# A change to a kernel

A Trainium2 kernel in Tile. Each change is traced through the code before it is run; then its result is given, and at the end why.

## The inputs

From the reference program:

~~~python
D_MODEL = 1024
BATCH = 1
SEQ = 256
DEPTH = 2
MEM_LEN = 256
LRU_WIDTH = D_MODEL // 2
LRU_BLOCKS = 8
LRU_BLOCK_DIM = LRU_WIDTH // LRU_BLOCKS
LRU_CONV = 4
LRU_C = 8.0
NSA_HEADS = 8
NSA_KV_HEADS = 2
HEAD_DIM = 64
CMP_LEN = 32
CMP_STRIDE = 16
CMP_HIDDEN = 128
SEL_BLOCK = 64
SEL_TOP = 16
WINDOW = 512
NSA_QBLOCK = 64
ROPE_THETA = 500000.0
ROT_DIM = HEAD_DIM // 4
SC_WIDTH = D_MODEL
SC_CONV = 3
XA_HEADS = 4
XA_HEAD_DIM = D_MODEL // XA_HEADS
N_GROUPS = 4
EXPERTS_PER_GROUP = 4
N_EXPERTS = N_GROUPS * EXPERTS_PER_GROUP
TOP_K = 2
D_EXPERT = D_MODEL // 2
EPS = 1e-6
NEG = -1e30
FORCE = 1e9
N_EVEN = (DEPTH + 1) // 2
N_ODD = DEPTH // 2
MIX_WIDTH = LRU_WIDTH + NSA_HEADS * HEAD_DIM
EVEN_SPLITS = (LRU_WIDTH, LRU_WIDTH, NSA_HEADS * HEAD_DIM) + (NSA_KV_HEADS * HEAD_DIM,) * 6 + (NSA_HEADS * 3,)
EVEN_PROJ = int(sum(EVEN_SPLITS))
EVEN_OFFSETS = tuple(int(o) for o in np.cumsum(EVEN_SPLITS)[:-1])
kernel_name = 'hybrid_rglru_nsa_shortconv_hmoe'
~~~

The reference program's inputs, by name, type and shape:

~~~text
x: float32 [1, 256, 1024]
mem: float32 [1, 256, 1024]
positions: int32 [1, 256]
norm_mix: float32 [2, 1024]
norm_xattn: float32 [2, 1024]
norm_mem: float32 [2, 1024]
norm_ffn: float32 [2, 1024]
norm_final: float32 [1024]
even_w_in: float32 [1, 1024, 2328]
even_w_out: float32 [1, 1024, 1024]
lru_conv_w: float32 [1, 4, 512]
lru_conv_b: float32 [1, 512]
lru_w_r: float32 [1, 8, 64, 64]
lru_b_r: float32 [1, 512]
lru_w_i: float32 [1, 8, 64, 64]
lru_b_i: float32 [1, 512]
lru_lambda: float32 [1, 512]
nsa_cmp_pos_k: float32 [1, 32, 64]
nsa_cmp_w1_k: float32 [1, 2048, 128]
nsa_cmp_w2_k: float32 [1, 128, 64]
nsa_cmp_pos_v: float32 [1, 32, 64]
nsa_cmp_w1_v: float32 [1, 2048, 128]
nsa_cmp_w2_v: float32 [1, 128, 64]
odd_w_in: float32 [1, 1024, 3072]
odd_conv_w: float32 [1, 3, 1024]
odd_w_out: float32 [1, 1024, 1024]
xa_wq: float32 [2, 1024, 1024]
xa_wk: float32 [2, 1024, 1024]
xa_wv: float32 [2, 1024, 1024]
xa_wo: float32 [2, 1024, 1024]
moe_w_group: float32 [2, 1024, 4]
moe_b_group: float32 [2, 4]
moe_w_expert: float32 [2, 1024, 16]
moe_b_expert: float32 [2, 16]
moe_w_gate: float32 [2, 16, 1024, 512]
moe_w_up: float32 [2, 16, 1024, 512]
moe_w_down: float32 [2, 16, 512, 1024]
~~~

## The kernel

This version passes the check below. Parts that the changes do not touch are left out, as marked.

~~~python
from contextlib import ExitStack, nullcontext
import numpy as np
import concourse.bass as bass
import concourse.tile as tile
from concourse import mybir
from concourse._compat import with_exitstack
F32 = mybir.dt.float32
F32R = mybir.dt.float32r
BF16 = mybir.dt.bfloat16
F16 = mybir.dt.float16
I32 = mybir.dt.int32
AF = mybir.ActivationFunctionType
ALU = mybir.AluOpType
AX = mybir.AxisListType
PSUM = bass.MemoryType.PSUM
D = 1024
T = 256
TT = 2
J = 8
NEG = -1e30
EPS = 1e-6
NE = 16
DE = 512
CAP = 64
NX = 7
SCALE = 1024.0
BREAK = 4
ROWS_PAIRS = 6
C_GELU = 0.7978845608028654
A_GELU = 0.044715
def bits(v, n):
    m, e = np.frexp(v)
    return float(np.ldexp(np.floor(np.ldexp(m, n)), int(e) - n))
def pieces(v, n, count):
    out = []
    for _ in range(count - 1):
        p = bits(v, n)
        out.append(p)
        v -= p
    out.append(float(np.float32(v)))
    return out
TWO_PI = pieces(6.283185307179586476925286766559, 10, 5)
INV_FREQ = [float(v) for v in (500000.0 ** (-np.arange(8) / 8.0)).astype(np.float32)]
@with_exitstack
def hybrid_trunk_kernel(ctx: ExitStack, tc: tile.TileContext, x, mem, positions, norm_mix, norm_xattn,
# ... lines 46 to 51 left out
    V, S, P, G = nc.vector, nc.scalar, nc.tensor, nc.gpsimd
    const = ctx.enter_context(tc.tile_pool(name="const", bufs=1))
    act8 = ctx.enter_context(tc.tile_pool(name="act8", bufs=4))
    kvp = ctx.enter_context(tc.tile_pool(name="kvp", bufs=1))
    spl = ctx.enter_context(tc.tile_pool(name="spl", bufs=3))
    sm = ctx.enter_context(tc.tile_pool(name="sm", bufs=2))
    wpool = ctx.enter_context(tc.tile_pool(name="wpool", bufs=6))
    psum = {t: ctx.enter_context(tc.tile_pool(name="ps" + t, bufs=n, space=PSUM))
            for t, n in (("A", 3), ("B", 2), ("C", 2), ("O", 1))}
    mctx = ExitStack()
    mix = mctx.enter_context(tc.tile_pool(name="mix", bufs=1))
    def bank(tag, name="ps"):
        return psum[tag].tile([128, 512], F32, tag=tag, name=name + tag)
    def busy(w, src, n, pinned=False):
        ps = bank("O", "busy")
        for _ in range(n):
            (mm if pinned else P.matmul)(ps[:, 0:src.free_size()], w, src, start=True, stop=True)
    def b8(name, dt=F32):
        return act8.tile([128, 2048], dt, tag="b8", name=name)
    def x8(shape, name, dt=F32):
        return extra.tile(shape, dt, tag="x", name=name)
    def first(n=4000):
        return tc.high_priority(offset=n)
    def mm(out, w, src, **how):
        tc.keep_in_program_order(P.matmul(out, w, src, **how))
    def behind(ins, other):
        tc.add_manual_dep(ins.ins, other.ins.name,
                          mybir.DependencyInfo(mybir.DependencyClass.NoSync, mybir.DependencyReason.DATA))
    def turn(out, src):
        tc.keep_in_program_order(P.transpose(out, src, ident))
    ones_b = const.tile([128, 128], BF16, name="ones_b")
    V.memset(ones_b, 1.0)
    busy(ones_b, ones_b[:, None, :].to_broadcast([128, 4, 128]), 16)
    h = const.tile([128, TT, D], F32, name="h")
    for tt in range(TT):
        nc.sync.dma_start(h[:, tt, :], x[0, tt * 128:(tt + 1) * 128, :])
    jp = mix.tile([128, 128], I32, name="jp")
    G.iota(jp, pattern=[[1, 128]], base=0, channel_multiplier=-1)
    ident = const.tile([128, 128], F32, name="ident")
    V.tensor_scalar(ident, jp, 0.0, None, op0=ALU.is_equal)
    ident_b = const.tile([128, 128], BF16, name="ident_b")
    V.tensor_copy(ident_b, ident)
    caus_b = mix.tile([128, 128], BF16, name="caus_b")
    V.tensor_scalar(caus_b, jp, 0.0, NEG, op0=ALU.is_gt, op1=ALU.mult)
    upper_b = const.tile([128, 128], BF16, name="upper_b")
    V.tensor_scalar(upper_b, jp, 0.0, None, op0=ALU.is_gt)
    iota64 = const.tile([128, CAP], F32, name="iota64")
    G.iota(iota64, pattern=[[1, CAP]], base=1, channel_multiplier=0, allow_small_or_imprecise_dtypes=True)
    earlier = const.tile([128, 4, 4], F32, name="earlier")
    G.iota(earlier, pattern=[[1, 4], [-1, 4]], base=0, channel_multiplier=0, allow_small_or_imprecise_dtypes=True)
    V.tensor_scalar(earlier, earlier, 0.0, None, op0=ALU.is_gt)
    cm_i = mix.tile([128, TT, 15], F32, name="cm_i")
    G.iota(cm_i, pattern=[[128, TT], [-16, 15]], base=-31, channel_multiplier=1,
           allow_small_or_imprecise_dtypes=True)
    cm01 = mix.tile([128, TT, 15], F32, name="cm01")
    V.tensor_scalar(cm01, cm_i, 0.0, None, op0=ALU.is_ge)
    cmneg = mix.tile([128, TT, 15], F32, name="cmneg")
    V.tensor_scalar(cmneg, cm_i, 0.0, NEG, op0=ALU.is_lt, op1=ALU.mult)
    four_id = const.tile([128, 32], F32, name="four_id")
# ... lines 111 to 113 left out
    mhalf = const.tile([128, 2], F32, name="mhalf")
    V.memset(mhalf, -0.5)
    side = const.tile([128, 2], F32, name="side")
    G.iota(side, pattern=[[127, 2]], base=-63, channel_multiplier=1, allow_small_or_imprecise_dtypes=True)
    V.tensor_scalar(side[:, 0:1], side[:, 0:1], 0.0, None, op0=ALU.is_le)
    V.tensor_scalar(side[:, 1:2], side[:, 1:2], 127.0, None, op0=ALU.is_gt)
    pnum = const.tile([128, 1], F32, name="pnum")
    G.iota(pnum, pattern=[[0, 1]], base=0, channel_multiplier=1, allow_small_or_imprecise_dtypes=True)
    dram = ctx.enter_context(tc.tile_pool(name="rows_of", bufs=1, space=bass.MemoryType.DRAM))
    Yd = [dram.tile([2 * T, D], F32, name=f"yd{l}") for l in range(2)]
    def clear_rows():
        z = mix.tile([128, D], F32, name="zero", tag="Pu", bufs=2)
        G.memset(z, 0.0)
        for l in range(2):
            for c in range(4):
                nc.gpsimd.dma_start(Yd[l][c * 128:(c + 1) * 128, :], z)
    gains = {}
    def load_gain(nm, src, l):
        t = const.tile([128, J], F32, name=f"{nm}{l}")
        nc.sync.dma_start(t, src[l].rearrange("(p j) -> p j", j=J))
        gains[nm, l] = t
    rows = mix.tile([104, 128], F32, name="rows")
# ... lines 136 to 150 left out
    def load_router(l, mp):
        t = mp.tile([128, J, 32], F32, name=f"wr{l}", tag="s2", bufs=3)
# ... lines 153 to 156 left out
        b = const.tile([128, 20], F32, name=f"rb{l}")
# ... lines 158 to 163 left out
    def square_sum(src, acc, eng, junk=None):
        if junk is None:
            junk = spl.tile([128, 512], BF16, name="junk" + eng, tag="hi" if eng == "S" else "lo")
        if eng == "S":
            S.activation(junk, src, AF.Square, accum_out=acc)
        else:
            V.scalar_tensor_tensor(junk, src, 1.0, src, op0=ALU.mult, op1=ALU.mult, accum_out=acc)
    def sumsq(src, engs="SV"):
        ss = sm.tile([128, 2, TT], F32, name="ss")
        for tt in range(TT):
            for half in range(2):
                square_sum(src[:, tt, half * 512:(half + 1) * 512], ss[:, half, tt:tt + 1], engs[half])
        return ss
    ss_of_h = []
    def h_add(tt, half, ps, ss=None):
        hs = h[:, tt, half * 512:(half + 1) * 512]
        V.tensor_add(hs, hs, ps)
        if ss is not None:
            square_sum(hs, ss[:, half, tt:tt + 1], "S", ps)
    def new_ss():
        ss = sm.tile([128, 2, TT], F32, name="ss2")
        ss_of_h.append(ss)
        return ss
    def rstd_of(ss, tt=None, rs=None, after=None):
        ms = sm.tile([128, TT], F32, name="ms")
        if rs is None:
            rs = sm.tile([128, TT], F32, name="rs")
        c = slice(0, TT) if tt is None else slice(tt, tt + 1)
        total = V.tensor_add(ms[:, c], ss[:, 0, c], ss[:, 1, c])
        if after is not None:
            behind(total, after)
        V.tensor_scalar(ms[:, c], ms[:, c], 1.0 / D, EPS, op0=ALU.mult, op1=ALU.add)
        G.tensor_tensor(rs[:, c], ms[:, c], mhalf[:, c], op=ALU.pow)
        return rs
    def halves(t):
        return [t[:, tt, :] for tt in range(TT)]
# ... lines 200 to 218 left out
    def wtile(shape, name="w"):
        return wpool.tile(shape, F32, tag="w", name=name)
    def load_cols(w2d, c0, n, jlo, jn):
        t = wtile([128, jn, n])
        nc.sync.dma_start(t, w2d.rearrange("(p j) n -> p j n", j=J)[:, jlo:jlo + jn, c0:c0 + n])
        return t
    def load_blk(w2d, c0, n, klo, kn):
        t = wtile([128, kn, n])
        nc.sync.dma_start(t, w2d.rearrange("(k p) n -> p k n", p=128)[:, klo:klo + kn, c0:c0 + n])
        return t
    def split(t):
        a, n = t.shape[1], t.shape[2]
        hi = spl.tile([128, a, n], F32R, tag="hi", name="hi")
        lo = spl.tile([128, a, n], F32R, tag="lo", name="lo")
        S.copy(hi, t)
        V.tensor_sub(lo, t, hi.bitcast(F32))
        return hi, lo
    def unit_splits(t):
        if isinstance(t, list):
            return t
        n = t.shape[2]
        per = 1024 // n
        out = []
        for s0 in range(0, t.shape[1], per):
            hi, lo = split(t[:, s0:s0 + per, :])
            out += [(hi[:, jj], lo[:, jj]) for jj in range(per)]
        return out
    def proj_T(loads, xh, xl, ps):
        for load, k0 in loads:
            parts = unit_splits(load())
            for tt in range(TT):
                sl = slice(tt * 128, (tt + 1) * 128)
                for jj, (hi, lo) in enumerate(parts):
                    k = k0 + jj
                    P.matmul(ps[tt], xh[:, k, sl], hi, start=(k == 0), stop=False)
                    P.matmul(ps[tt], xh[:, k, sl], lo, start=False, stop=False)
                    P.matmul(ps[tt], xl[:, k, sl], hi, start=False, stop=(k == J - 1))
            yield
    def proj_F(loads, xh, xl, ps):
        for load, k0 in loads:
# ... lines 259 to 262 left out
            for js in groups:
                for b in range(nf // 2):
                    for low in range(2):
                        for f in (2 * b, 2 * b + 1):
                            o, fs = ps[b][:, f % 2, :], slice(f * 128, (f + 1) * 128)
                            for jj in js:
                                (hi, lo), k = parts[jj], k0 + jj
                                if low:
                                    P.matmul(o, lo[:, fs], xh[:, k, :], start=False, stop=(k == J - 1),
                                             skip_group_check=True)
                                else:
                                    P.matmul(o, hi[:, fs], xh[:, k, :], start=(k == 0 and f % 2 == 0), stop=False,
                                             skip_group_check=True)
                                    P.matmul(o, hi[:, fs], xl[:, k, :], start=False, stop=False,
                                             skip_group_check=True)
            yield
    def col_loads(w2d, c0, n=512):
        if n == 256:
            return [(lambda: load_cols(w2d, c0, n, 0, 8), 0)]
        return [(lambda j0=j0: load_cols(w2d, c0, n, j0, 4), j0) for j0 in (0, 4)]
    def blk_loads(w2d, c0):
        return [(lambda k0=k0: load_blk(w2d, c0, 512, k0, 4), k0) for k0 in (0, 4)]
    def gen_F(w2d, c0, n, xh, xl, use, loads=None):
        ps = [bank("A", "F").rearrange("p (f t) -> p f t", f=2) for _ in range(n // 256)]
        for last, _ in enumerate(proj_F(loads or col_loads(w2d, c0, n), xh, xl, ps)):
            if last == (0 if n == 256 else 1):
                for i, b in enumerate(ps):
                    use(i, b)
            yield
    def gen_T(loads, xh, xl, use):
        ps = [bank("A", "T") for _ in range(TT)]
        for last, _ in enumerate(proj_T(loads, xh, xl, ps)):
            if last == 1:
                for tt in range(TT):
                    use(tt, ps[tt])
            yield
    def run(gen, n=10 ** 6):
        for _ in range(n):
            if next(gen, 0) == 0:
                return
    kv_tiles = {}
    rs_mem = const.tile([128, TT], F32, name="rs_mem")
    def gen_kv(l):
        m = kvp.tile([128, 2048], F32, tag="VM", name=f"mem{l}").rearrange("p (t d) -> p t d", t=TT)
# ... lines 307 to 312 left out
        KT = kvp.tile([128, J, T], F32, tag="KT", name="KT")
        for half in range(2):
            def use(i, b):
                S.copy(KT[:, half * 4 + 2 * i:half * 4 + 2 * i + 2, :], b)
            yield from gen_F(xa_wk[l], half * 512, 512, mh, ml, use)
        VM = kvp.tile([128, TT, D], F32, tag="VM", name="VM")
        kv_tiles[l] = KT, VM
        for half in range(2):
            def use(tt, b):
                S.copy(VM[:, tt, half * 512:(half + 1) * 512], b)
            yield from gen_T(col_loads(xa_wv[l], half * 512), mh, ml, use)
    def out_proj(loads_of, xh, xl, first_half_done=None):
        ss = new_ss()
        for half in range(2):
            def use(tt, b):
                if half and tt and first_half_done:
                    first_half_done()
                h_add(tt, half, b, ss)
            run(gen_T(loads_of(half), xh, xl, use))
    def cross_attn(l, kv, n_before, n_mid, first_half_done):
# ... lines 333 to 337 left out
            def use(i, b):
                S.copy(qT[:, half * 4 + 2 * i:half * 4 + 2 * i + 2, :], b)
            run(gen_F(xa_wq[l], half * 512, 512, xh, xl, use))
        run(kv, n_mid)
        KT, VM = kv_tiles[l]
        Pt = x8([128, TT, 4, T], "Pt")
        PT = x8([128, 2, 4, T], "PT")
        scale = 1.0 / 16.0
        units = [(tt, hp) for tt in range(TT) for hp in range(2)]
        sco = {}
        def score(u):
            tt, hp = units[u]
            s = sco[u] = bank("B", "s").rearrange("p (h m) -> p h m", h=2)
            for hh in range(2):
                hd = 2 * hp + hh
                for k in range(2):
                    P.matmul(s[:, hh, :], qT[:, 2 * hd + k, tt * 128:(tt + 1) * 128], KT[:, 2 * hd + k, :],
                             start=(k == 0), stop=(k == 1))
        with first():
            score(0)
            score(1)
            for u, (tt, hp) in enumerate(units):
                s = sco.pop(u)
                mx = sm.tile([128, 2], F32, name="xmx")
                V.tensor_reduce(mx, s, axis=AX.X, op=ALU.max)
                nm = sm.tile([128, 2], F32, name="xnm")
                V.tensor_scalar(nm, mx, -scale, None, op0=ALU.mult)
                su = sm.tile([128, 2], F32, name="xsu")
                for hh in range(2):
                    S.activation(Pt[:, tt, 2 * hp + hh, :], s[:, hh, :], AF.Exp, bias=nm[:, hh:hh + 1],
                                 scale=scale, accum_out=su[:, hh:hh + 1])
                rc = sm.tile([128, 2], F32, name="xrc")
                V.reciprocal(rc, su)
                for hh in range(2):
                    pv = Pt[:, tt, 2 * hp + hh, :]
                    V.tensor_scalar(pv, pv, rc[:, hh:hh + 1], None, op0=ALU.mult)
                if u + 2 < len(units):
                    score(u + 2)
                pt = bank("C", "t").rearrange("p (m h t) -> p m h t", m=2, h=2)
                for hh in range(2):
                    for m in range(2):
                        P.transpose(pt[:, m, hh, :], Pt[:, tt, 2 * hp + hh, m * 128:(m + 1) * 128], ident)
                S.copy(PT[:, :, 2 * hp:2 * hp + 2, tt * 128:(tt + 1) * 128], pt)
        oh = b8("oh", F32R).rearrange("p (f t) -> p f t", f=J)
        ol = b8("ol", F32R).rearrange("p (f t) -> p f t", f=J)
# ... lines 383 to 392 left out
    def route(mp, l, lp, rs, meanwhile):
        def small(name, *shape):
            return sm.tile([128] + list(shape), F32, name=name, bufs=1)
        NG = 5 * TT
# ... lines 397 to 401 left out
        scratch = mp.tile([128, 512], F32, name="scratch", tag="s2", bufs=3)
        above, ties = (scratch[:, i * 160:(i + 1) * 160].rearrange("p (g e f) -> p g e f", e=4, f=4) for i in (0, 1))
        V.tensor_tensor(ties, a, b, op=ALU.is_equal)
        V.tensor_mul(ties, ties, earlier[:, None, :, :].to_broadcast([128, NG, 4, 4]))
        V.tensor_tensor(above, a, b, op=ALU.is_gt)
        V.tensor_add(above, above, ties)
        rank = small("rank", NG, 4)
        V.tensor_reduce(rank, above, axis=AX.X, op=ALU.add)
# ... lines 410 to 412 left out
        def experts(x):
            return x.rearrange("p (t g) e -> p t g e", t=TT)[:, :, 1:5, :]
        def group_of(x):
            return x.rearrange("p (t g) e -> p t g e", t=TT)[:, :, 0, :]
        shape = [128, TT, 4, 4]
        gsel = group_of(one)[:, :, :, None].to_broadcast(shape)
        selb = sm.tile([128, TT, NE], BF16, name="selb", bufs=1)
        V.tensor_tensor(selb.rearrange("p t (g e) -> p t g e", g=4), experts(s12), gsel, op=ALU.mult)
        cps = bank("C", "cnt")[:, 0:48].rearrange("p (a e) -> p a e", a=3)
        P.matmul(cps[:, 0, :], upper_b, selb[:, 0, :], start=True, stop=True)
        P.matmul(cps[:, 1, :], ones_b, selb[:, 0, :], start=True, stop=False)
        P.matmul(cps[:, 1, :], upper_b, selb[:, 1, :], start=False, stop=True)
        P.matmul(cps[:, 2, :], ones_b, selb[:, 0, :], start=True, stop=False)
        P.matmul(cps[:, 2, :], ones_b, selb[:, 1, :], start=False, stop=True)
        meanwhile()
        posm = small("posm", TT, NE)
        V.scalar_tensor_tensor(posm, cps[:, 0:2, :], 1.0, selb, op0=ALU.add, op1=ALU.mult)
        over = sm.tile([128, 1], I32, name="over", bufs=1)
        vals = sm.tile([128, TT, NE, 5], BF16, name="vals", bufs=1)
        posm2 = sm.tile([128, TT, NE], F32, name="posm2", bufs=1)
        def rest(after):
            m1, m2 = small("m1", NG), small("m2", NG)
            behind(V.tensor_reduce(m1, lo, axis=AX.X, op=ALU.max), after)
            two, gx = small("two", NG, 4), small("gx", TT, 4)
            G.tensor_sub(two, s12, one)
            t5 = m1.rearrange("p (t g) -> p t g", t=TT)
            G.tensor_sub(gx, group_of(lo), t5[:, :, 0:1].to_broadcast([128, TT, 4]))
            S.activation(gx, gx, AF.Exp)
            second = small("second", NG, 4)
            G.tensor_mul(second, two, lo)
            behind(V.tensor_reduce(m2, second, axis=AX.X, op=ALU.add), after)
            gs = small("gs", TT)
            V.tensor_reduce(gs, gx, axis=AX.X, op=ALU.add)
            V.reciprocal(gs, gs)
            G.tensor_sub(m2, m2, m1)
            S.activation(m2, m2, AF.Exp)
            wa, wb = small("wa", NG), small("wb", NG)
            V.tensor_scalar(wa, m2, 1.0, None, op0=ALU.add)
            V.reciprocal(wa, wa)
            w5 = wa.rearrange("p (t g) -> p t g", t=TT)
            G.tensor_mul(w5, w5, gs[:, :, None].to_broadcast([128, TT, 5]))
            G.tensor_mul(wb, wa, m2)
            first_w = small("second", NG, 4)
            G.tensor_mul(first_w, one, wa[:, :, None].to_broadcast([128, NG, 4]))
            G.tensor_mul(two, two, wb[:, :, None].to_broadcast([128, NG, 4]))
            G.tensor_add(two, two, first_w)
            gate = small("gate", TT, NE)
            G.tensor_tensor(gate.rearrange("p t (g e) -> p t g e", g=4), experts(two), gsel, op=ALU.mult)
            left = small("left", TT, NE)
            G.tensor_copy(vals[:, :, :, 0], gate)
            G.tensor_sub(left, gate, vals[:, :, :, 0])
            G.tensor_copy(vals[:, :, :, 1], left)
            G.tensor_sub(vals[:, :, :, 2], left, vals[:, :, :, 1])
            G.tensor_copy(vals[:, :, :, 3], pnum[:, :, None].to_broadcast([128, TT, NE]))
            for tt in range(TT):
                G.tensor_scalar(vals[:, tt, :, 4].rearrange("p (g e) -> p g e", g=4), rank[:, tt * 5 + 1:tt * 5 + 5, :],
                                2.0, float(tt - 8), op0=ALU.mult, op1=ALU.add)
            G.tensor_copy(posm2, posm)
            cmax = small("cmax", 1)
            behind(V.tensor_reduce(cmax, cps[:, 2, :], axis=AX.X, op=ALU.max), after)
            V.tensor_scalar(over, cmax, float(-CAP), None, op0=ALU.add)
        return vals, posm, posm2, over, rest
    def dispatch(mp, l, xs, vals, posm, e0, n, by_rows, x_tag="XgT", late=None):
        Pm = mp.tile([128, TT, n, CAP], F16, name="Pm", tag="s2", bufs=3)
# ... lines 477 to 479 left out
        N = n * CAP
        Xg = [mp.tile([128, J, 128], F32, name="XgT", tag=x_tag) for _ in range(n // 2)]
        per = 512 // N
        def gather(lo, hi):
# ... lines 484 to 489 left out
            for j0, parts in steps:
                for jj in range(per):
                    for tt, part in parts:
                        mm(banks[j0][:, jj, :], xs[part][:, tt, :, j0 + jj], Pm[:, tt].rearrange("p e s -> p (e s)"),
                           start=(jj == 0 and (tt, part) == order[0]), stop=((tt, part) == order[-1]),
                           skip_group_check=True)
            for pi in range(n // 2):
                for j in range(lo, hi):
# ... lines 498 to 501 left out
                        out_ = V.tensor_scalar(Xg[pi][:, j, :], src, g, None, op0=ALU.mult)
            if late:
                late[1](out_)
        pairs = [[X] for X in Xg]
        def rest():
            for pi in range(n // 2):
                ps = bank("C", "pt")
                vp = ps[:, 0:10]
                hot = [Pm[:, tt, 2 * pi:2 * pi + 2, :].rearrange("p e s -> p (e s)") for tt in range(TT)]
                for tt in range(TT):
                    mm(vp, hot[tt], vals[:, tt, e0 + 2 * pi:e0 + 2 * pi + 2, :].rearrange("p e c -> p (e c)"),
                       start=(tt == 0), stop=(tt == TT - 1))
                v2 = sm.tile([128, 2, 5], F32, name="v2")
                V.tensor_tensor(v2, vp.rearrange("p (e c) -> p e c", e=2),
                                side[:, :, None].to_broadcast([128, 2, 5]), op=ALU.mult)
                V.tensor_add(v2[:, 0, :], v2[:, 0, :], v2[:, 1, :])
                gsl = sm.tile([128, 1], F32, name="gslr", tag="gsl" + x_tag, bufs=3 if x_tag == "XgT" else 1)
                V.tensor_reduce(gsl, v2[:, 0, 0:3], axis=AX.X, op=ALU.add)
                if by_rows:
                    row = sm.tile([128, 2], I32, name="row", tag="row" + x_tag, bufs=3 if x_tag == "XgT" else 1)
                    V.scalar_tensor_tensor(v2[:, 1, 0:1], v2[:, 0, 4:5], 128.0, v2[:, 0, 3:4], op0=ALU.mult, op1=ALU.add)
                    if x_tag == "XgT":
                        V.tensor_scalar(row[:, 0:1], v2[:, 1, 0:1], 1024.0, None, op0=ALU.add)
                    else:
                        for nh in range(2):
                            V.tensor_scalar(row[:, nh:nh + 1], v2[:, 1, 0:1], 2.0, 2048.0 + nh, op0=ALU.mult, op1=ALU.add)
                    pairs[pi] += [row, gsl]
                    continue
                for tt in range(TT):
                    mm(ps[:, 256 + tt * 128:256 + (tt + 1) * 128], hot[tt], ident_b, start=True, stop=True)
                PT = mp.tile([128, T], F32R, name="PT", tag="XgO")
                V.tensor_copy(PT, ps[:, 256:512])
                pairs[pi] += [PT, gsl]
        gather(0, J)
        return pairs, rest
    DOWN = [(0, D, j, 1) for j in range(4)]
    DOWN_EACH = [(0, D, j, 2) for j in (0, 2)]
    DOWN_LAST = [(c0, 512, j, 2) for c0 in (0, 512) for j in (0, 2)]
    DOWN_ROWS = [(c0, 512, j, 1) for c0 in (0, 512) for j in range(4)]
    def way_of(n):
        return (2, DOWN) if n == 0 else (2, DOWN_LAST) if n == NE // 2 - 1 else (4, DOWN_EACH)
    def pair_chunks(l, e0, step, down):
        parts = []
        for w3 in (moe_w_gate[l], moe_w_up[l]):
            parts.append([((step, DE, False), w3[e0:e0 + 2].rearrange("e (p j) f -> p e j f", j=J)[:, :, j0:j0 + step, :])
                          for j0 in range(0, J, step)])
        w3 = moe_w_down[l][e0:e0 + 2].rearrange("e (p j) n -> p e j n", j=4)
        parts.append([((jn, cn, cn < D), w3[:, :, j0:j0 + jn, c0:c0 + cn]) for c0, cn, j0, jn in down])
        return parts
    def chunks_in_turn(l):
        for e in range(0, NE, 2):
            yield from sum(pair_chunks(l, e, 1, DOWN_ROWS), [])
    def chunks_ahead(l):
        down = []
        for n in range(NE // 2):
            gate, up, next_down = pair_chunks(l, 2 * n, *way_of(n))
            yield from down + gate + up if n == BREAK else gate + down + up
            down = next_down
        yield from down
    class Stream:
        def __init__(self, chunks, ring, held=2):
            self.chunks, self.ring, self.n, self.free, self.ready, self.sizes = list(chunks), ring, 0, len(ring), [], []
            self.place, self.end = 0, len(self.chunks) - held
            self.fill()
        def release(self):
            self.end = len(self.chunks)
            self.fill()
        def load(self):
            self.free += self.sizes.pop(0)
            self.fill()
        def fill(self):
            while self.n < self.end:
                (rows_, cols, half_rows), src = self.chunks[self.n]
                size = 2 if rows_ * cols == 2048 else 1
                if size > self.free:
                    return
                self.n += 1
                self.free -= size
                self.sizes.append(size)
                self.ready.append(self.each(rows_, cols, src) if size == 2 else self.both(rows_, cols, src, half_rows))
        def slot(self):
            self.place += 1
            return self.ring[(self.place - 1) % len(self.ring)]
        def each(self, rows_, cols, src):
            out = []
            for i in range(2):
                slot = self.slot()
                n = rows_ // len(slot)
                tiles = []
                for part, (pool, tag) in enumerate(slot):
                    t = pool.tile([128, n, cols], F32, tag=tag, name="we")
                    nc.sync.dma_start(t, src[:, i, part * n:(part + 1) * n, :])
                    tiles.append(t)
                out.append((n, tiles))
            return lambda i, jj: out[i][1][jj // out[i][0]][:, jj % out[i][0]]
        def both(self, rows_, cols, src, half_rows):
            slot = self.slot()
            if len(slot) == 1:
                (pool, tag), = slot
                t = pool.tile([128, 2, rows_, cols], F32, tag=tag, name="we")
# ... lines 602 to 608 left out
            for i, (pool, tag) in enumerate(slot):
                t = pool.tile([128, rows_, cols], F32, tag=tag, name="we")
# ... lines 611 to 613 left out
        def take(self):
            return self.ready.pop(0)
    class Direct:
        def __init__(self, chunks, pool):
            self.chunks, self.pool = chunks, pool
        def take(self):
            _, src = next(self.chunks)
            out = []
            for i in range(2):
                t = self.pool.tile([128, 1, 512], F32, tag="s2", name="wov", bufs=3)
                G.dma_start(t, src[:, i])
                out.append(t)
            return lambda i, jj: out[i][:, jj]
        def load(self):
            pass
    def expert_pair(mp, l, stream, pair, step, cuts, by_rows, ss=None, rest=None, start=False, hold=False):
        XgT = pair[0]
        acc = {}
        for nm in "gu":
            acc[nm] = bank("A", "e" + nm)
            for j0 in range(0, J, step):
                with first() if rest and start else nullcontext():
                    ws = stream.take()
                    for jj in range(step):
                        j = j0 + jj
                        for i in range(2):
                            mm(acc[nm][i * 64:(i + 1) * 64, :], XgT[:, j, i * 64:(i + 1) * 64], ws(i, jj),
                               start=(j == 0), stop=(j == J - 1))
                    stream.load()
                    if rest and nm == ("u" if start else "g") and j0 + step == J // 2:
                        rest()
                        rest = None
                if j0 + step in ((J // 2, J) if nm == "g" else (J // 2, J - step) if ss is not None else ()):
                    yield
        PT, gsl = pair[1:]
        hs = mp.tile([128, DE], F32, name="hs", tag="s2", bufs=3)
        S.activation(hs, acc["g"], AF.Tanh, scale=0.5)
        V.scalar_tensor_tensor(hs, hs, 1.0, acc["g"], op0=ALU.add, op1=ALU.mult)
        V.scalar_tensor_tensor(hs, hs, 0.5, acc["u"], op0=ALU.mult, op1=ALU.mult)
        yield
        hp = bank("C", "h").rearrange("p (j s) -> p j s", j=4)
        h4 = hs.rearrange("p (f j) -> p f j", j=4)
        for j in range(4):
            turn(hp[:, j, :], h4[:, :, j])
        hT = mp.tile([128, 4, 128], F32, name="hT", tag="s2", bufs=3)
        S.copy(hT, hp)
        yield
        py = [bank("B", "ey") for _ in range(2)] if cuts is DOWN_ROWS else [bank("A", "ey"), bank("O", "ey")]
        def down(nh, j, i, w):
            mm(py[nh][i * 64:(i + 1) * 64, :], hT[:, j, i * 64:(i + 1) * 64], w, start=(j == 0), stop=(j == 3))
        def back_by_rows(nh):
            if cuts is DOWN_ROWS:
                y = mp.tile([128, 512], F32, name="yo", tag="s2", bufs=3)
                S.activation(y, py[nh], AF.Copy, scale=gsl)
                G.indirect_dma_start(out=Yd[l].rearrange("r (h n) -> (r h) n", h=2),
                                     out_offset=bass.IndirectOffsetOnAxis(ap=PT[:, nh:nh + 1], axis=0), in_=y,
                                     in_offset=None, bounds_check=4 * T - 1, oob_is_err=False)
                return
            if nh == 0:
                rows_.append(mp.tile([128, D], F32, name="y", bufs=1))
                S.activation(rows_[0][:, 0:512], py[nh], AF.Copy, scale=gsl)
                return
            V.tensor_scalar(rows_[0][:, 512:D], py[nh], gsl, None, op0=ALU.mult)
            G.indirect_dma_start(out=Yd[l], out_offset=bass.IndirectOffsetOnAxis(ap=PT[:, 0:1], axis=0), in_=rows_[0],
                                 in_offset=None, bounds_check=2 * T - 1, oob_is_err=False)
        rows_ = []
        def out_of_psum(nh):
            if by_rows:
                return back_by_rows(nh)
            if nh == 0:
                rows_.append(mp.tile([128, D], F32R, name="yh", tag="y", bufs=1))
            yh = rows_[0][:, nh * 512:(nh + 1) * 512]
            yl = mp.tile([128, 512], F32R, name="yl", tag="s2", bufs=3)
            S.activation(yh, py[nh], AF.Copy, scale=gsl)
            low = V.scalar_tensor_tensor(yl, py[nh], gsl, yh.bitcast(F32), op0=ALU.mult, op1=ALU.subtract)
            if ss is not None:
                tc.keep_in_program_order(low)
            back.append((nh, yh, yl))
        def to_tokens():
            nh, yh, yl = back.pop(0)
            for tt in range(TT):
                po = bank("B" if ss is None or nh == 0 else "A", "po")
                ts_ = slice(tt * 128, (tt + 1) * 128)
                mm(po, PT[:, ts_], yh, start=True, stop=False)
                mm(po, PT[:, ts_], yl, start=False, stop=True)
                if ss is None:
                    h_add(tt, nh, po)
                else:
                    sums.append((tt, nh, po))
        def last_sums():
            for tt, nh, po in sums:
                h_add(tt, nh, po, ss)
        back, sums = [], []
        for c0, cn, j0, jn in cuts:
            ws = stream.take()
            halves = range(c0 // 512, (c0 + cn) // 512)
            for jj in range(jn):
                for nh in halves:
                    for i in range(2):
                        down(nh, j0 + jj, i, ws(i, jj)[:, nh * 512 - c0:nh * 512 - c0 + 512])
            stream.load()
            if hold and j0 == 0:
                yield
            if j0 + jn == 4:
                if back:
                    to_tokens()
                for nh in halves:
                    out_of_psum(nh)
        yield
        while back:
            to_tokens()
            if back:
                yield
        last_sums()
    scaled = []
    def scale_half(s, tt, after=None):
        with first():
            if tt == 0:
                s[:] = [sm.tile([128, TT], F32, name=nm) for nm in ("rs", "rsx")]
                s.append(act8.tile([128, 2, TT, D], F16, tag="b8", name="xs"))
            rs, rsx, xsb = s[:3]
            rstd_of(ss_of_h[-1], tt, rs, after)
            V.tensor_scalar(rsx[:, tt:tt + 1], rs[:, tt:tt + 1], SCALE, None, op0=ALU.mult)
            s.append(S.activation(xsb[:, 0, tt, :], h[:, tt, :], AF.Copy, scale=rsx[:, tt:tt + 1]))
    def moe(l, ring, fill=None, n_fill=0):
        with ExitStack() as mctx:
            mp = mctx.enter_context(tc.tile_pool(name=f"moe{l}", bufs=1, reuse_waits="tile"))
            with first():
                load_router(l, mp)
            if fill is not None:
                run(fill, n_fill)
            stream = Stream(chunks_ahead(l), ring)
            with first():
                rs, rsx, xsb, high0 = scaled[:4]
                xsh, xsl = xsb[:, 0], xsb[:, 1]
                low = V.scalar_tensor_tensor(xsl[:, 0, :], h[:, 0, :], rsx[:, 0:1], xsh[:, 0, :],
                                             op0=ALU.mult, op1=ALU.subtract)
                tc.keep_in_program_order(low)
                scale_half(scaled, 1, low)
                hT = [mp.tile([128, TT, 4, 128], F32, name="hTr", tag=t) for t in ("XgT", "XgO")]
                lg = bank("C", "lg")[:, 0:T].rearrange("p (t n) -> p t n", t=TT)
                lp = bank("C", "lp")[:, 0:2 * 32].rearrange("p (t e) -> p t e", t=TT)
                lgT = mp.tile([128, TT, 128], F32, name="lgT", tag="s2", bufs=3)
                def transposed(tt, half):
                    ps = bank("B", "n")
                    for k in range(4):
                        P.transpose(ps[:, k * 128:(k + 1) * 128],
                                    h[:, tt, (4 * half + k) * 128:(4 * half + k + 1) * 128], ident)
                    copied = (S.copy if half else V.tensor_copy)(hT[half][:, tt].rearrange("p k t -> p (k t)"), ps)
                    if half and tt:
                        behind(copied, high0)
                    for k in range(4):
                        mm(lg[k * 32:(k + 1) * 32, tt, :], wr[l][:, 4 * half + k, :], hT[half][:, tt, k, :],
                           start=(half == 0 and tt == 0), stop=(half == 1), skip_group_check=True)
                def by_token(tt):
                    copied = V.tensor_copy(lgT[:, tt, :], lg[:, tt, :])
                    if tt:
                        behind(copied, low)
                    mm(lp[:, tt, :], lgT[:, tt, :], four_id, start=True, stop=True)
# ... lines 773 to 781 left out
                def low_part(half):
                    c = slice(half * 512, (half + 1) * 512)
                    tc.keep_in_program_order(
                        V.scalar_tensor_tensor(xsl[:, 1, c], h[:, 1, c], rsx[:, 1:2], xsh[:, 1, c],
                                               op0=ALU.mult, op1=ALU.subtract))
                xs = [xsb[:, i].rearrange("p t (a j) -> p t a j", j=J) for i in range(2)]
                vals, posm, posm2, over, gates = route(mp, l, lp, rs, lambda: low_part(0))
            def overflow():
                n_over = nc.values_load(over[0:1, 0:1])
                with tc.If(n_over > 0):
                    with tc.For_i(0, 3, 1):
                        V.tensor_scalar(posm2, posm2, float(-CAP), None, op0=ALU.add)
                        rest = Direct(chunks_in_turn(l), mp)
                        for e in range(0, NE, 2):
                            pairs, last_part = dispatch(mp, l, xs, vals, posm2, e, 2, True, "XgO")
                            last_part()
                            run(expert_pair(mp, l, rest, pairs[0], 1, DOWN_ROWS, True))
            def get_rows():
                yrs = [wtile([128, TT, D], "yr") for _ in range(2)]
                for r, yr in enumerate(yrs):
                    for tt in range(TT):
                        nc.sync.dma_start(yr[:, tt, :], Yd[l][r * T + tt * 128:r * T + (tt + 1) * 128, :])
                return yrs
            def experts():
                for n in range(NE // 2):
                    with first() if n == 0 else nullcontext():
                        (pair,), last_part = dispatch(mp, l, xs, vals, posm, 2 * n, 2, n < ROWS_PAIRS,
                                                      late=None if n else (lambda: low_part(1), gates))
                    if n == BREAK:
                        last_part()
                    last = n == NE // 2 - 1
                    yield expert_pair(mp, l, stream, pair, *way_of(n), n < ROWS_PAIRS,
                                      new_ss() if last else None, None if n == BREAK else last_part, n == 0, n == BREAK - 1)
            pairs = experts()
# ... lines 816 to 849 left out
    def even_mixer(kv_fill):
        w = even_w_in[0]
        load_gain("mix", norm_mix, 0)
        xh, xl = norm_T(h, rstd_of(sumsq(h)), gains["mix", 0], "x",
                        halves(kvp.tile([128, TT, D], F32, tag="KT", name="xs")))
        Xp = mix.tile([128, 2, 2, 128], F32, name="Xp")
        def use_kc(i, ps):
            for kv in range(2):
                for g in range(2):
                    for par in range(2):
                        (V.tensor_copy if par else S.copy)(Xp[par * 64:(par + 1) * 64, kv, g, :],
                                                           ps[g * 64:(g + 1) * 64, kv, par::2])
        run(gen_F(w, 1536, 256, xh, xl, use_kc))
        wgl = mix.tile([128, J, 24], F32, name="wgl")
        nc.sync.dma_start(wgl, w.rearrange("(p j) n -> p j n", j=J)[:, :, 2304:2328])
        load_rows()
        pos_i = mix.tile([128, TT], I32, name="pos_i")
        nc.sync.dma_start(pos_i, positions[0].rearrange("(t p) -> p t", p=128))
        w2 = {}
        for nm, src in (("k", nsa_cmp_w2_k), ("v", nsa_cmp_w2_v)):
            t = mix.tile([128, 64], F32, name=f"w2{nm}")
            nc.sync.dma_start(t, src[0])
            w2[nm] = t
        kv_tm = mix.tile([128, TT, 512], F32, name="kv_tm")
        run(gen_T(col_loads(w, 1792), xh, xl, lambda tt, b: S.copy(kv_tm[:, tt, :], b)))
        glh = mix.tile([128, J, 24], F32R, name="glh")
        gll = mix.tile([128, J, 24], F32R, name="gll")
# ... lines 877 to 879 left out
        for k in range(J):
            P.matmul(glp, glh[:, k, :], xh[:, k, :], start=(k == 0), stop=False)
            P.matmul(glp, glh[:, k, :], xl[:, k, :], start=False, stop=False)
            P.matmul(glp, gll[:, k, :], xh[:, k, :], start=False, stop=(k == J - 1))
        glT = mix.tile([24, T], F32, name="glT")
        V.tensor_copy(glT, glp)
# ... lines 886 to 895 left out
        pf = mix.tile([128, TT], F32, name="pf", bufs=1)
        V.tensor_copy(pf, pos_i)
        def t16(name):
            return mix.tile([128, TT, 8], F32, name=name, bufs=1)
# ... lines 900 to 904 left out
        def rint(o, i, sc):
            V.tensor_scalar(o, i, sc, magic, op0=ALU.mult, op1=ALU.add)
            V.tensor_scalar(o, o, -magic, None, op0=ALU.add)
# ... lines 908 to 910 left out
        def red(kk, f):
            V.scalar_tensor_tensor(r, kk, -f, r, op0=ALU.mult, op1=ALU.add)
# ... lines 913 to 930 left out
        q_tm = mix.tile([128, TT, 512], F32, name="q_tm", tag="qtm")
        def use_q(tt, b):
            S.copy(q_tm[:, tt, :].rearrange("p (hh g d) -> p g hh d", g=2, hh=4),
                   b.rearrange("p (g hh d) -> p g hh d", g=2, hh=4))
        run(gen_T(col_loads(w, 1024), xh, xl, use_q))
        kcT = mix.tile([128, 2, 15], F32, name="kcT")
        vc = mix.tile([64, 2, 64], F32, name="vc")
        G.memset(kcT, 0.0)
        G.memset(vc, 0.0)
        for kv in range(2):
            Xq = mix.tile([128, 16, 2, 16], F32, name="Xq", tag="Pu", bufs=2)
# ... lines 942 to 954 left out
            four = mix.tile([128, 128], F32, name="four")
            V.tensor_copy(four, parts)
            hp = bank("B", "cp")[:, 0:32]
            P.matmul(hp, four, four_id, start=True, stop=True)
            hp = hp.rearrange("p (g n) -> p g n", g=2)[:, :, 0:15]
            hcT = mix.tile([128, 2, 15], F32, name="hcT")
            t1 = mix.tile([128, 2, 15], F32, name="ht1")
            S.activation(t1, hp, AF.Square)
            V.tensor_scalar(t1, t1, A_GELU, 1.0, op0=ALU.mult, op1=ALU.add)
            V.tensor_mul(t1, t1, hp)
            S.activation(t1, t1, AF.Tanh, scale=C_GELU)
            V.tensor_scalar(t1, t1, 0.5, 0.5, op0=ALU.mult, op1=ALU.add)
            V.tensor_mul(hcT, t1, hp)
            o2 = bank("B", "cp")
            for g in range(2):
# ... lines 970 to 975 left out
        qr = mix.tile([128, TT, 512], F32, name="qr", tag="qr")
        G.tensor_copy(qr.rearrange("p t (h d) -> p (t h) d", d=64)[:, :, 16:],
                      q_tm.rearrange("p t (h d) -> p (t h) d", d=64)[:, :, 16:])
        rt = [mix.tile([128, 8, 8], F32, name=f"rt{i}", bufs=1) for i in range(4)]
        def rope(srcs, dsts, tt, n):
            a, b = srcs
            shp = [128, n, 8]
            c_b = cs[:, tt, None, :].to_broadcast(shp)
            s_b = sn[:, tt, None, :].to_broadcast(shp)
            tl = [t[:, 0:n, :] for t in rt]
            V.tensor_mul(tl[0], a, c_b)
            V.tensor_mul(tl[1], b, s_b)
            V.tensor_mul(tl[2], b, c_b)
            V.tensor_mul(tl[3], a, s_b)
            V.tensor_sub(dsts[0], tl[0], tl[1])
            V.tensor_add(dsts[1], tl[2], tl[3])
        qnT = mix.tile([128, 4, T], F32, name="qnT")
        qrT = mix.tile([128, 4, T], F32, name="qrT")
        kT = mix.tile([128, 2, T], F32, name="kT")
# ... lines 995 to 1011 left out
        gates = mix.tile([128, TT, 8, 3], F32, name="gates")
# ... lines 1013 to 1018 left out
        xlr = mix.tile([128, 4, T + 3], F32, name="xlr", tag="xlr")
# ... lines 1020 to 1022 left out
        on = mix.tile([128, 4, T], F32, name="on")
        Pc = mix.tile([128, 4, 2, 32], F32, name="Pc")
        G.memset(Pc, 0.0)
        for tt in range(TT):
# ... lines 1027 to 1033 left out
            mx = mix.tile([128, 4, 2], F32, name="cmx", bufs=2)
# ... lines 1035 to 1037 left out
            su = mix.tile([128, 4, 2], F32, name="csu", bufs=2)
# ... lines 1039 to 1042 left out
            V.tensor_mul(Pc4, Pc4, cm01[:, tt, None, None, :].to_broadcast([128, 4, 2, 15]))
            pt = bank("C", "pt")[:64, :].rearrange("p (h t) -> p h t", h=4)
            for hh in range(4):
                P.transpose(pt[:, hh, :], Pc[:, hh].rearrange("p g n -> p (g n)"), ident)
            PcT = mix.tile([64, 4, 128], F32, name="PcT", tag="PTu", bufs=2)
            S.copy(PcT, pt)
            P.matmul(O4, vc.rearrange("p g d -> p (g d)"), PcT, start=True, stop=False, skip_group_check=True)
            nh = 4 if tt == 0 else 2
            N = 128 * (tt + 1)
            units = [(br, h0) for br in range(2) for h0 in range(0, 4, nh)]
            for ui, (br, h0) in enumerate(units):
                Pu = mix.tile([128, 2, nh, N], F32, name="Pu", tag="Pu", bufs=2)
                ss = [bank("B", "s").rearrange("p (h n) -> p h n", h=nh) for _ in range(2)]
                for g in range(2):
                    P.matmul(ss[g][:, :, N - 128:N], ident_b, caus_b[:, None, :].to_broadcast([128, nh, 128]),
                             start=True, stop=False, skip_group_check=True)
                for hh in range(nh):
                    for g in range(2):
                        P.matmul(ss[g][:, hh, :], qrT[g * 64:(g + 1) * 64, h0 + hh, ts_],
                                 kT[g * 64:(g + 1) * 64, br, 0:N], start=False, stop=(hh == nh - 1),
                                 skip_group_check=True)
                mx = mix.tile([128, 2, nh], F32, name="smx", tag="smx", bufs=2)
                for g in range(2):
                    V.tensor_reduce(mx[:, g, :], ss[g], axis=AX.X, op=ALU.max)
                nm = mix.tile([128, 2, nh], F32, name="snm", tag="snm", bufs=2)
                V.tensor_scalar(nm, mx, -sc, None, op0=ALU.mult)
                su = mix.tile([128, 2, nh], F32, name="ssu", tag="ssu", bufs=2)
# ... lines 1070 to 1076 left out
                for g in range(2):
# ... lines 1078 to 1082 left out
                    PT = mix.tile([128, tt + 1, nh, 128], F32, name="PTu", tag="PTu", bufs=2)
# ... lines 1084 to 1090 left out
        def t4(name):
            return mix.tile([128, 4], F32, name=name, bufs=1)
# ... lines 1093 to 1097 left out
        G.tensor_tensor(y, ee, y, op=ALU.pow)
# ... lines 1099 to 1112 left out
        hb = mix.tile([128, 8], F32, name="hb", bufs=1)
        V.tensor_scalar(hb, RT[:, 20:28], 0.5, None, op0=ALU.mult)
        bd = {}
        for nm, src in (("r", lru_w_r), ("i", lru_w_i)):
            t = mix.tile([128, 4, 128], F32, name=f"bd{nm}")
# ... lines 1118 to 1123 left out
        gel = mix.tile([128, 4, T], F32, name="gel")
        run(gen_F(w, 512, 512, xh, xl, lambda i, b: S.copy(gel[:, 2 * i:2 * i + 2, :], b)))
        xc = mix.tile([128, 4, T], F32, name="xc", tag="qr")
        tr = mix.tile([128, 4, T], F32, name="tr")
        ti = mix.tile([128, 4, T], F32, name="ti")
        rc = mix.tile([128, 4, T], F32, name="rc", tag="qtm")
        tg = mix.tile([128, 4, T], F32, name="tg", tag="xlr")
# ... lines 1131 to 1147 left out
        G.tensor_scalar(tg, tg, A_GELU, 1.0, op0=ALU.mult, op1=ALU.add)
        G.tensor_mul(tg, tg, gel)
        S.activation(tg, tg, AF.Tanh, scale=C_GELU)
        G.tensor_scalar(tg, tg, 1.0, None, op0=ALU.add)
# ... lines 1152 to 1165 left out
        def loads(half):
            c0 = half * 512
            def attn_rows():
                b = wtile([128, 4, 512])
                for g in range(2):
                    nc.sync.dma_start(b[g * 64:(g + 1) * 64], even_w_out[0, 512 + g * 256:768 + g * 256, c0:c0 + 512]
                                      .rearrange("(k d) n -> d k n", d=64))
                return b
            return [(lambda: load_blk(even_w_out[0], c0, 512, 0, 4), 0), (attn_rows, 4)]
        out_proj(loads, yh, yl)
    def odd_mixer(kv, n_before):
# ... lines 1177 to 1180 left out
        def cut_first():
            t = early[0][0]()
            hi, lo = (spl.tile([128, 2, 512], F32R, tag=nm, name=nm) for nm in ("hi", "lo"))
            tc.keep_in_program_order(S.copy(hi, t[:, 0:2]))
            tc.keep_in_program_order(V.tensor_sub(lo, t[:, 0:2], hi.bitcast(F32)))
            cut.extend((hi[:, jj], lo[:, jj]) for jj in range(2))
            hi, lo = split(t[:, 2:4])
            cut.extend((hi[:, jj], lo[:, jj]) for jj in range(2))
            early[0] = (lambda: cut, 0)
        with first():
            xh, xl = norm_T(h, rstd_of(ss_of_h[-1]), gains["mix", 1], "x",
                            [spl.tile([128, D], F32, name="xs", tag=t) for t in ("hi", "lo")], meanwhile=cut_first)
# ... lines 1193 to 1211 left out
            def use_b(i, ps):
                y2 = yc[:, 2 * i:2 * i + 2, :]
                fs = slice(4 * half + 2 * i, 4 * half + 2 * i + 2)
                V.tensor_mul(y2, y2, ps)
                S.copy(yh[:, fs, :], y2)
                V.tensor_sub(yl[:, fs, :], y2, yh[:, fs, :].bitcast(F32))
            run(gen_F(w, c0, 512, xh, xl, use_b))
        out_proj(lambda half: blk_loads(odd_w_out[0], half * 512), yh, yl)
    RT = const.tile([128, 104], F32, name="RT")
# ... lines 1221 to 1223 left out
    extra = ctx.enter_context(tc.tile_pool(name="extra", bufs=NX, reuse_waits="tile"))
# ... lines 1225 to 1239 left out
    gf = extra.tile([128, D], F32, name="gf", tag="x")
# ... lines 1241 to 1252 left out
_INS = ['x', 'mem', 'positions', 'norm_mix', 'norm_xattn', 'norm_mem', 'norm_ffn', 'norm_final', 'even_w_in',
# ... lines 1254 to 1257 left out
_OUTS = [((1, 256, 1024), 'float32')]
def kernel(**inputs):
# ... lines 1260 to 1263 left out
    for name in _INS:
        a = np.ascontiguousarray(inputs[name])
        arrays[f"in_{name}_dram"] = a
        args.append(nc.dram_tensor(f"in_{name}_dram", a.shape, mybir.dt.from_np(a.dtype), kind="ExternalInput").ap())
    for i, (shape, dtype) in enumerate(_OUTS):
        dt = mybir.dt.from_np(np.dtype(dtype))
        args.append(nc.dram_tensor(f"out_{i}_dram", shape, dt, kind="ExternalOutput").ap())
# ... lines 1271 to 1275 left out
~~~

## The check

Each version is built for the chip and then run in the instruction-level simulator with its race detector on. The run must end, and the outputs must be finite and agree with the reference within bounds. A version can fail by a data race, a semaphore race, a deadlock, NaN or inf, wrong values, a read of memory that it has not written, or a refusal by the build. The simulator fills memory that was never written with NaN and refuses most reads of bytes that still belong to an earlier tile. Tile gives a tile its slot at its first write; tiles of one tag take their slots in the order in which the code first writes them, while other ready work may be reordered; a deadlock over slots is found when the kernel is built.

## Change 1, to the kernel above

~~~diff
--- before.py
+++ after.py
@@ -655,7 +655,8 @@
         h4 = hs.rearrange("p (f j) -> p f j", j=4)
         for j in range(4):
             turn(hp[:, j, :], h4[:, :, j])
-        hT = mp.tile([128, 4, 128], F32, name="hT", tag="s2", bufs=3)
+        hT = (mp.tile([128, D], F32, name="hT", tag="y", bufs=1)[:, 0:512].rearrange("p (j s) -> p j s", j=4) if hold
+              else mp.tile([128, 4, 128], F32, name="hT", tag="s2", bufs=3))
         S.copy(hT, hp)
         yield
         py = [bank("B", "ey") for _ in range(2)] if cuts is DOWN_ROWS else [bank("A", "ey"), bank("O", "ey")]
@@ -713,6 +714,7 @@
                         down(nh, j0 + jj, i, ws(i, jj)[:, nh * 512 - c0:nh * 512 - c0 + 512])
             stream.load()
             if hold and j0 == 0:
+                branch[:] = [py[0]]
                 yield
             if j0 + jn == 4:
                 if back:
@@ -725,7 +727,9 @@
             if back:
                 yield
         last_sums()
-    scaled = []
+    scaled, branch = [], []
+    nought = const.tile([128, 32], BF16, name="nought")
+    G.memset(nought, 0.0)
     def scale_half(s, tt, after=None):
         with first():
             if tt == 0:
@@ -789,6 +793,8 @@
             def overflow():
                 n_over = nc.values_load(over[0:1, 0:1])
                 with tc.If(n_over > 0):
+                    P.matmul(branch[0][0:32, 0:32], nought, ident_b[:, 0:32], start=False, stop=False,
+                             skip_group_check=True)
                     with tc.For_i(0, 3, 1):
                         V.tensor_scalar(posm2, posm2, float(-CAP), None, op0=ALU.add)
                         rest = Direct(chunks_in_turn(l), mp)
~~~

### Trace

1. Hunks in order.
 - Hunk 1: `hT` of the pair with `hold` moves from tag "s2" (bufs=3) to a [128, D] F32 tile of tag "y" (bufs=1), viewed as [128, 4, 128].
 - Hunk 2: at the hold point, `branch[:] = [py[0]]` records a PSUM bank of tag "A".
 - Hunk 3: `branch` is created, and `nought`, a [128, 32] BF16 const tile, is zeroed by GpSimd.
 - Hunk 4: inside the `tc.If`, before the loop, a 32x32 matmul goes into `branch[0]` with start=False.

2. Who gets `hold`? The call passes `n == BREAK - 1`, so n=3 in each layer. Overflow pairs take the default False and keep "s2". The view: 512 columns split j=4 gives s=128, matching `S.copy(hT, hp)`, where `hp` is [128, 4, 128]. `down` reads `hT[:, j, i*64:(i+1)*64]`, which stays legal as a 64-column F32 stationary operand.

3. Does the single "y" slot form a cycle? Its users are `y` of by-rows pairs (n=0..5), `yh` for n=6 and 7, and now hT of pair 3. The printed `name="y"` tile carries no tag; the later `tag="y"` points to one shared tag. If the tags were separate, there would be even less to wait for.

4. First writes in order around n=3. `chunks_ahead` yields gate, previous down, up for n=3, so pair 2's down chunks are taken before pair 3's up chunks. `out_of_psum(0)` and `(1)` follow pair 2's last down chunk with no yield between. Pair 3 reaches `S.copy(hT, hp)` only after its up chunks. The order is y2, hT3, y3. hT3 waits for y2's scatter, which needs nothing from pair 3.

5. Does y3 need the slot while hT3 is still read? n=3 uses DOWN_EACH, cuts (0, D, 0, 2) and (0, D, 2, 2). Each cut covers nh 0 and 1. The first does j=0,1, giving 8 matmuls, then the hold; the second does j=2,3, giving 8 more. Only at `j0 + jn == 4` does `back_by_rows(0)` write y3. All 16 readers of hT3 precede it and none depends on y3, so the slot turns over. The n=0 trip (no hT in "y") and n=7 (`yh` after y5 and yh6) are unchanged.

6. Does the overflow body touch "y" while hT3 is held? With `cuts is DOWN_ROWS` its output is `yo` in "s2"; weights, Pm, hs and its own hT are "s2" as well. hT3 is therefore outside the loop's rotation, and "s2" has one holder fewer.

7. Is `branch` filled before `branch[0]`? The hold assigns it just before its yield. The driver that calls `overflow()` is in the left-out part of moe, so the position is not shown. The chunk order for n=4, `down + gate + up`, and the hold yield fit a call at that point. For layer 1 the list is overwritten by its own pair 3; a stale bank would need a call before that hold, which no printed line shows.

8. Is the matmul legal? lhsT [128, 32] BF16, rhs [128, 32] BF16, output [32, 32] F32 at partition 0. K=128 spans all rows, as in the neighbouring matmuls. `nought` is fully written by `G.memset`; `ident_b` is const and copied from `ident`.

9. Does it damage py[0]? At j=0, i=0 a start=True matmul writes partitions 0..63 over 512 columns. The Trainium skill's PSUM page says a matmul without first_mm adds where the bit is set and clears nothing. The bits of columns 0..31 in quadrant 0 are set, so zero is added, and j=2,3 go on accumulating. If the branch is not taken, nothing happens at all.

10. Is its order safe? It uses plain `P.matmul`, not `mm`, but it writes the same tile as the `down` matmuls, and those write dependencies fix it between j=1 and j=2. All are TensorE writes, and the tensor engine page has matmuls complete in program order. No second engine touches that bank until `back_by_rows`.

11. Do the banks suffice? py[1] sits in "O"; overflow uses "B" for its `ey` and "C" for `pt` and `h`. Tag "A" has 3: py[0] of pair 3, then `eg` and `eu` of an overflow pair. Each overflow pair frees `eg` and `eu` through `hs`, so the loop turns on two banks without needing py[0].

12. Space: `nought` adds 64 bytes per partition; the "y" slot was already 4 KiB. The full total cannot be formed from the printed lines.

13. Weighing: no certain fault appears. The riskiest access is the conditional accumulate into the live py[0], closed by the zeros from `G.memset(nought, 0.0)` and by the start=True matmul at j=0. The remaining doubt is the unseen driver and scheduling around the If. The forecast is that the version will pass.

Verdict before the run: it passes the check (chance of passing: 80 in 100).

### Result

The version deadlocked.

~~~text
DeadlockException: Deadlock detected!
Tile egA_3486 (needed by I-3415, BassTileLoopBlock from kernel.py::798) is waiting for a slot of tag 'A' of pool 'psA' (bufs=3); only 1 of that tag's slots is held (by eyA_3392), but this control-flow block can't start until as many are free as its body uses.
If the tiles on a line above must be live at the same time, raise bufs= for their tag or give some of them another tag.
  line 1277, in kernel: with tile.TileContext(nc) as tc:
~~~

## Trying a fix

The message says that `egA_3486`, needed by the loop block at line 798, waits for tag 'A' of psA (bufs=3): `eyA_3392` holds one slot, and the block cannot start until all it uses are free. The eight overflow pairs each take `eg` and `eu` from "A", so likely all three slots count. `eyA` is pair 3's `py[0]`, live across the hold. The new `P.matmul(branch[0]...` writes that bank inside the If, so pair 3's j=2,3 matmuls must follow the If. `eyA` is freed only after them: a cycle. One repair is to keep the loop off tag "A". `py[0]` cannot move to "O", whose only bank holds `py[1]`, while "B" and "C" are used by the loop. "B" suits `eg` and `eu`, since each overflow pair runs to its end and `hs` frees both before `ey` is written.

~~~diff
--- before.py
+++ after.py
@@ -631,5 +631,5 @@
         acc = {}
         for nm in "gu":
-            acc[nm] = bank("A", "e" + nm)
+            acc[nm] = bank("B" if cuts is DOWN_ROWS else "A", "e" + nm)
             for j0 in range(0, J, step):
                 with first() if rest and start else nullcontext():
~~~

The printed loop lines then take only "B" and "C", so `eyA` and `eyO` may stay held across the If. "B" already had two `ey` tiles per overflow pair; now `eg`, `eu`, `ey`, `ey` follow one another, never more than two live. The left-out `gather` banks likely avoid "A", since the message names `eg` although `gather` comes first. A second blocked tag, such as "s2", could still be hidden. On balance a pass is expected. Chance of passing: 77 in 100.

The patched version passed the check.

The run confirms that taking `eg` and `eu` of overflow pairs out of "A" cures the deadlock: the new matmul still orders the If before the rest of `down`, and `eyA` may stay held. It shows no second fault; the version was not run on a chip. What the left-out `gather` lines take was a guess. That the If stands at pair 3's hold also rests on left-out lines of `moe`; the message, which names `eyA_3392` as the held tile, agrees with it. Given up: overflow's accumulators now share two "B" banks with its `ey`, instead of taking theirs from the three banks of tag "A", which the main pairs use too.

## Why change 1 failed

The deciding rule for tag 'A' here is, as the message puts it: this control-flow block can't start until as many of that tag's slots are free as its body uses. With two free slots not enough, the body must count all three.

In the passing kernel no printed line inside the If touched `py[0]`, so the remaining `down` matmuls could likely be ordered before the block (not run).

On a chip. The build stops while the instructions are being ordered, so no program exists and nothing reaches a chip.

On a chip. The build stops while the instructions are being ordered, so no program exists and nothing reaches a chip.

The trace in hindsight. Step 11 went wrong: "the loop turns on two banks without needing py[0]". It assumed that a loop body takes slots one at a time, as straight-line code does, and counted only one pair's `eg` and `eu`.

Step 10 had half the cycle in hand: the write dependencies fix the new matmul between j=1 and j=2. It closed on ordering and did not ask what that does to the bank's release. Step 13's "no certain fault appears" and its forecast rest on step 11.

Hunk 1 was the printed hint. `hT` of the pair with `hold` left "s2", a tag the body uses, for "y", which the body's printed lines do not use. That makes sense if a tile held across the block must leave the body enough slots of its tag. Step 6 made this check for "y" and "s2"; the same check on `py[0]` meets `bank("A", "e" + nm)`, the line that the patched version changes.

The deciding steps that hold are 2, 5 and 9.

To carry over. When a change makes an If or loop block touch a tile that was first written before the block, treat that tile as held across the block, and with it any tile whose last use must then follow the block. Check that each still leaves the block's whole body enough free slots of its tag, not only enough for what one iteration holds at a time.
